# A change to a kernel

A Trainium2 kernel in Tile. Each change is traced through the code before it is run; then its result is given, and at the end why.

## The inputs

From the reference program:

~~~python
D_MODEL = 1024
BATCH = 1
SEQ = 256
DEPTH = 2
N_MIXERS = 4
N_HEADS = 4
HEAD_DIM = 64
MIX_WIDTH = N_HEADS * HEAD_DIM
D_FF = 2816
PLE_DIM = 256
NORM_EPS = 1e-6
NEG_BIG = -1e30
POS_BIG = 1e30
GATE_FLOOR = 1e-20
NSA_CMP_BLOCK = 32
NSA_CMP_STRIDE = 16
NSA_SEL_BLOCK = 64
NSA_TOP_N = 16
NSA_WINDOW = 512
NSA_Q_CHUNK = 64
NSA_CMP_HIDDEN = 128
NSA_WIDTHS = (MIX_WIDTH, HEAD_DIM, HEAD_DIM, HEAD_DIM, HEAD_DIM, HEAD_DIM, HEAD_DIM, 3 * N_HEADS)
HGRN_CHUNK = 32
HGRN_WIDTHS = (MIX_WIDTH, MIX_WIDTH, MIX_WIDTH, MIX_WIDTH)
RET_CHUNK = 64
RET_ROPE_BASE = 10000.0
RET_GN_EPS = 1e-5
RET_WIDTHS = (MIX_WIDTH, MIX_WIDTH, MIX_WIDTH, MIX_WIDTH)
RWKV_W_RANK = 64
RWKV_A_RANK = 64
RWKV_G_RANK = 128
RWKV_GN_EPS = 64e-5
RWKV_WIDTHS = (MIX_WIDTH, MIX_WIDTH, MIX_WIDTH, RWKV_W_RANK, RWKV_A_RANK, RWKV_G_RANK)
RWKV_IN = sum(RWKV_WIDTHS)
GROUP_WIDTHS = (sum(NSA_WIDTHS), sum(HGRN_WIDTHS), sum(RET_WIDTHS), RWKV_IN)
D_IN = sum(GROUP_WIDTHS)
~~~

The reference program's inputs, by name, type and shape:

~~~text
x: float32 [1, 256, 1024]
p: float32 [2, 1, 256, 256]
norm_mix: float32 [2, 1024]
w_in: float32 [2, 1024, 3724]
nsa_pos_k: float32 [2, 32, 64]
nsa_pos_v: float32 [2, 32, 64]
nsa_cmp_k1: float32 [2, 2048, 128]
nsa_cmp_k2: float32 [2, 128, 64]
nsa_cmp_v1: float32 [2, 2048, 128]
nsa_cmp_v2: float32 [2, 128, 64]
hgrn_lb_logits: float32 [2, 256]
hgrn_norm: float32 [2, 256]
ret_norm_g: float32 [2, 256]
ret_norm_b: float32 [2, 256]
rwkv_mu: float32 [2, 1024]
rwkv_w0: float32 [2, 256]
rwkv_w_up: float32 [2, 64, 256]
rwkv_a0: float32 [2, 256]
rwkv_a_up: float32 [2, 64, 256]
rwkv_g_up: float32 [2, 128, 256]
rwkv_k_k: float32 [2, 256]
rwkv_k_a: float32 [2, 256]
rwkv_r_k: float32 [2, 256]
rwkv_norm_g: float32 [2, 256]
rwkv_norm_b: float32 [2, 256]
w_branch: float32 [2, 4, 256, 1024]
w_gate: float32 [2, 4, 1024, 1024]
b_gate: float32 [2, 4, 1024]
w_out: float32 [2, 1024, 1024]
norm_ffn: float32 [2, 1024]
w_ffn_gate: float32 [2, 1024, 2816]
w_ffn_up: float32 [2, 1024, 2816]
w_ffn_down: float32 [2, 2816, 1024]
norm_ple: float32 [2, 1024]
w_ple_gate: float32 [2, 1024, 1024]
w_ple_proj: float32 [2, 256, 1024]
norm_final: float32 [1024]
~~~

## The kernel

This version passes the check below. Parts that the changes do not touch are left out, as marked.

~~~python
import contextlib
import math
import numpy as np
import concourse.bass as bass
import concourse.tile as tile
from concourse import mybir
import concourse._compat as _compat
def _quiet(msg, *args, **kwargs):
    kwargs.pop("level", None)
_compat.warn_once_per_call_stack = _quiet
_compat.log.warn_once_per_call_stack = _quiet
try:
    bass.log.warn_once_per_call_stack = _quiet
except Exception:
    pass
F32 = mybir.dt.float32
F32R = mybir.dt.float32r
BF = mybir.dt.bfloat16
I32 = mybir.dt.int32
AF = mybir.ActivationFunctionType
OP = mybir.AluOpType
AX = mybir.AxisListType
PS = bass.MemoryType.PSUM
P = 128
L = 2
T = 256
DM = 1024
DFF = 2816
NF = DFF // P
EPS = 1e-6
V_MIX, V_FFN, V_PLE, V_BG = 0, 8, 16, 24
V_HN, V_RG, V_RB, V_MU, V_W0, V_A0, V_KK, V_KA, V_RK, V_NG, V_NB, V_LB = 56, 58, 60, 62, 70, 72, 74, 76, 78, 80, 82, 84
V_NF = 88
NV = 96
S_VEC = 0
S_WAU, S_GUP, S_K2, S_V2, S_PK, S_PV = (NV + x for x in (0, 256, 512, 640, 704, 720))
NS = S_PV + 16
C_ID, C_COS, C_SIN, C_DEC = 0, 128, 384, 640
C_RM = C_DEC + 4 * 256
C_CM = C_RM + 256
C_SEL = C_CM + 32
C_BD = C_SEL + 2
C_CS = C_BD + 128
NC_ = C_CS + 32
C_XM = NC_
C_HM = C_XM + 384
C_CA = C_HM + 288
C_NM = C_CA + 32
NCALL = C_NM + 256
LEVELS = (1, 2, 4, 8, 16, 32)
QUADS = (1, 4, 16)
BUFS = {"A": 18, "B": 13, "U": 6, "T": 6, "Y0": 2, "Y1": 2, "Y2": 2, "Y3": 2, "M": 4}
WRAW, WSPL = 4, 3
PBUFS = {"pA": 2, "pB": 3, "mm": 3}
def shape_constants():
    c = np.zeros((P, NCALL), np.float32)
    a = np.arange(P)
    c[:, C_ID:C_ID + P] = np.eye(P)
    inv = 10000.0 ** (-np.arange(0, 64, 2, dtype=np.float64) / 64)
    ang = np.arange(T, dtype=np.float32)[None, :] * inv.astype(np.float32)[a % 32][:, None]
    c[:, C_COS:C_COS + T] = np.cos(ang.astype(np.float64))
    c[:, C_SIN:C_SIN + T] = np.sin(ang.astype(np.float64)) * np.where(a % 64 < 32, 1.0, -1.0)[:, None]
    lg = np.log(1.0 - np.exp2(-5.0 - np.arange(4, dtype=np.float64)))
    for h in range(4):
        for blk, (s0, t0) in enumerate(((0, 0), (0, P))):
            dp = (t0 + a)[None, :] - (s0 + a)[:, None]
            dec = np.where(dp >= 0, np.exp(np.maximum(dp, 0) * lg[h]), 0.0) * 0.125
            o = C_DEC + h * 256 + blk * P
            c[:, o:o + P] = dec
    s = (a % 64)[:, None]
    t = np.arange(64)[None, :]
    strict, incl = (s < t), (s <= t)
    c[:, C_RM:C_RM + 64] = strict
    c[:, C_RM + 64:C_RM + 128] = incl
    c[:, C_RM + 128:C_RM + 192] = incl
    c[:, C_RM + 192:C_RM + 256] = strict
    for i, m in enumerate(LEVELS):
        ok = (s // (2 * m) == t // (2 * m)) & (s % (2 * m) < m) & (t % (2 * m) >= m)
        c[:, C_XM + 64 * i:C_XM + 64 * (i + 1)] = ok
    sc = a % 64
    o = C_HM
    for m in QUADS:
        for b in range(16 // m):
            for n in (3, 2, 1):
                for w in range(n * m):
                    c[:, o] = (sc // (4 * m) == b) & (sc % (4 * m) // m == w // m)
                    o += 1
    c[:, C_NM:C_NM + P] = np.where(a[None, :] <= a[:, None], 0.0, -1e30)
    c[:, C_NM + P:C_NM + 2 * P] = c[:, C_NM:C_NM + P]
    for tc_ in range(2):
        n = np.arange(16)[None, :]
        ok = (n < 15) & (n * 16 + 31 <= (tc_ * P + a)[:, None])
        c[:, C_CA + 16 - 16 * tc_:C_CA + 32 - 16 * tc_] = np.where(ok, 0.0, -1e30)
        c[:, C_CM + 16 * tc_:C_CM + 16 * tc_ + 16] = ok
    c[:64, C_SEL] = 1.0
    c[64:, C_SEL + 1] = 1.0
    for q in range(4):
        for i in range(2):
            for n in range(15):
                c[32 * q + 16 * i + n, C_CS + 16 * i + n] = 1.0
                c[32 * q + 16 * i + 15, C_CS + 16 * i + n] = 1.0
    c[:64, C_BD:C_BD + 64] = 1.0
    c[64:, C_BD + 64:C_BD + 128] = 1.0
    return c
class Trunk:
    def __init__(self, nc, tc, ins, out):
        self.nc, self.tc, self.ins, self.out = nc, tc, ins, out
    def t(self, shape, tag, dt=F32, bufs=1):
        self.n += 1
        return self.act.tile(list(shape), dt, tag=tag, name=f"{tag}_{self.n}", bufs=bufs)
    def g(self, shape, stream=None, dt=F32):
        s = stream or self.stream
        return self.t(shape, s, dt, bufs=BUFS[s])
    def ps(self, shape, kind=None):
        kind = kind or "p" + self.stream
        self.n += 1
        return self.psp.tile(list(shape), F32, tag=kind, name=f"{kind}_{self.n}", bufs=PBUFS[kind])
    def run(self):
        tc = self.tc
        self.n = 0
        with (
            tc.tile_pool(name="const", bufs=1) as self.cst,
            tc.tile_pool(name="act", bufs=1) as self.act,
            tc.tile_pool(name="w", bufs=1) as self.wp,
            tc.tile_pool(name="ps", bufs=1, space=PS) as self.psp,
        ):
            self.body()
    @contextlib.contextmanager
    def lane(self, name, after=()):
        tc, p = self.tc, self.lanes
        tc.cur_priority = max([p[name]] + [p[a] for a in after])
        yield
        p[name] = tc.cur_priority
    def w_load(self, src, parts=1):
        nc = self.nc
        n = src.shape[-1]
        self.n += 1
        raw = self.wp.tile([P, 1024], F32, tag="wr", name=f"wr{self.n}", bufs=WRAW)
        hi = self.wp.tile([P, 1024], F32R, tag="wh", name=f"wh{self.n}", bufs=WSPL)
        lo = self.wp.tile([P, 1024], F32R, tag="wl", name=f"wl{self.n}", bufs=WSPL)
        self.wcount += 1
        e = nc.gpsimd if self.wcount % 4 == 3 else nc.vector
        if self.lo_plan:
            e = nc.gpsimd if self.lo_plan.pop(0) == "P" else nc.vector
        for i in range(0, n, n // parts):
            s = slice(i, i + n // parts)
            self.last_load = nc.sync.dma_start(raw[:, s], src[:, s])
            nc.scalar.activation(hi[:, s], raw[:, s], AF.Copy)
            e.tensor_sub(lo[:, s], raw[:, s], hi[:, s])
        return hi, lo
    def w_tiles(self, src, parts=1):
        tiles = []
        for g in src:
            hi, lo = self.w_load(g, parts)
            tiles += [(hi[:, i:i + P], lo[:, i:i + P]) for i in range(0, g.shape[-1], P)]
        return tiles
    def mm3(self, out, whi, wlo, xhi, xlo, start, stop):
        mm = self.nc.tensor.matmul
        mm(out, wlo, xhi, start=start, stop=False)
        mm(out, whi, xlo, start=False, stop=False)
        mm(out, whi, xhi, start=False, stop=stop)
    def mm2(self, out, w, x, start, stop):
        for q in (0, 64):
            self.nc.tensor.matmul(out[q:q + 64], w[:, q:q + 64], x, start=start, stop=stop, tile_position=(0, q),
                                  skip_group_check=True)
    def gemm_chunk(self, out, src, xs):
        k = 0
        for g in src:
            hi, lo = self.w_load(g)
            n = g.shape[-1] // P
            for i in range(n):
                s = slice(i * P, (i + 1) * P)
                self.mm3(out, hi[:, s], lo[:, s], xs[k][0], xs[k][1], k == 0, k == len(xs) - 1)
                k += 1
        assert k == len(xs)
    def gemm_pair(self, ps, srcs, xs, late=0):
        if not late:
            for c in range(2):
                self.gemm_chunk(ps[:, c], srcs[c], xs)
            return
        n = len(xs)
        w = [self.ahead.pop(0) if self.ahead else self.w_tiles(srcs[c]) for c in range(2)]
        for ks in (range(n - late), range(n - late, n)):
            for c in range(2):
                for k in ks:
                    hi, lo = w[c][k]
                    mm = self.nc.tensor.matmul
                    mm(ps[:, c], lo, xs[k][0], start=c == 0 and k == 0, stop=False, skip_group_check=True)
                    mm(ps[:, c], hi, xs[k][1], start=False, stop=False, skip_group_check=True)
                    mm(ps[:, c], hi, xs[k][0], start=False, stop=k == n - 1, skip_group_check=True)
    def pair(self, srcs, xs, late=0, kind="mm", split=False):
        if not split:
            ps = self.ps([P, 2, T], kind)
            self.gemm_pair(ps, srcs, xs, late)
            return [(0, ps)]
        parts = []
        for c, k in enumerate(("mm", "pA")):
            ps = self.ps([P, 1, T], k)
            self.gemm_chunk(ps[:, 0], srcs[c], xs)
            parts.append((c, ps))
        return parts
    def rsqrt(self, src, n, scale, add, mx=None):
        nc = self.nc
        x = self.t([P, n], f"rs_x{n}{self.stream}", bufs=2)
        if mx is None:
            nc.vector.tensor_scalar(x, src, scale, add, op0=OP.mult, op1=OP.add)
        else:
            nc.vector.tensor_scalar(x, src, mx, None, op0=OP.max)
        i = self.t([P, n], f"rs_i{n}{self.stream}", I32, bufs=2)
        nc.vector.tensor_scalar(i, x.bitcast(I32), -0.5, float(0x5F1FFFF9), op0=OP.mult, op1=OP.add)
        s = i.bitcast(F32)
        u = self.t([P, n], f"rs_u{n}{self.stream}", bufs=2)
        z = self.t([P, n], f"rs_z{n}{self.stream}", bufs=2)
        y = self.t([P, n], f"rs_y{n}{self.stream}", bufs=2)
        c = 0.703952253
        nc.vector.tensor_mul(u, x, s)
        nc.vector.tensor_mul(u, u, s)
        nc.vector.scalar_tensor_tensor(z, u, -2.38924456, s, op0=OP.add, op1=OP.mult)
        nc.vector.scalar_tensor_tensor(u, z, c * c, x, op0=OP.mult, op1=OP.mult)
        nc.vector.tensor_mul(u, u, z)
        nc.vector.tensor_scalar(z, z, -0.375 * c, None, op0=OP.mult)
        nc.vector.scalar_tensor_tensor(u, u, -10.0 / 3.0, u, op0=OP.add, op1=OP.mult)
        nc.vector.scalar_tensor_tensor(y, u, 5.0, z, op0=OP.add, op1=OP.mult)
        return y
    def h_done(self, ch, gcol, tag=None, first=False, part=None):
        nc = self.nc
        p, c = divmod(ch, 2)
        hc = self.h[:, ch]
        if gcol is not None:
            if c == 0:
                if tag is None:
                    self.xp[p] = (self.xh[:, ch:ch + 2, :], self.xl[:, ch:ch + 2, :])
                else:
                    self.xp[p] = (self.g([P, 2, T], tag[p], F32R), self.g([P, 2, T], tag[p], F32R))
            hi, lo = self.xp[p]
            nc.scalar.activation(hi[:, c], hc, AF.Copy, scale=gcol(ch))
            nc.vector.scalar_tensor_tensor(lo[:, c], hc, gcol(ch), hi[:, c], op0=OP.mult, op1=OP.subtract)
        if p < 3 and c == 0:
            return
        if (c == 0 or p < 3) and not (part and part.start):
            sq = self.sqr = self.g([P, 2, T], "B")
        sq = self.sqr
        if first:
            if c == 1:
                nc.gpsimd.tensor_mul(sq, self.h[:, ch - 1:ch + 1], self.h[:, ch - 1:ch + 1])
        elif p == 3:
            ts = part or slice(0, T)
            self.last_sq = nc.scalar.activation(sq[:, c, ts], hc[:, ts], AF.Square)
            if ts.stop < T:
                return
        else:
            nc.scalar.activation(sq, self.h[:, ch - 1:ch + 1], AF.Square)
        if p == 0:
            self.acc = sq
        elif p < 3 - (gcol is None):
            nc.gpsimd.tensor_add(self.acc, self.acc, sq)
        if p == 2:
            self.accs = [self.acc, sq] if gcol is None else [self.acc]
            for a in self.accs:
                nc.gpsimd.tensor_add(a[:, 0], a[:, 0], a[:, 1])
            self.accs = [a[:, 0] for a in self.accs]
        elif p == 3 and c == 1:
            self.accs += [sq[:, 0], sq[:, 1]]
            if gcol is not None:
                nc.gpsimd.tensor_add(sq[:, 0], sq[:, 0], sq[:, 1])
                self.accs.pop()
    def h_stat(self, last=False):
        nc = self.nc
        ps = self.ps([P, 512], "pB")
        n = len(self.accs)
        for i, a in enumerate(self.accs):
            for tc_ in range(2):
                nc.tensor.matmul(ps[:, tc_:tc_ + 1], a[:, tc_ * P:(tc_ + 1) * P], self.inv_dm,
                                 start=i == 0 and tc_ == 0, stop=i == n - 1, skip_group_check=True)
        self.rt = self.rsqrt(ps[:, 0:2], 2, 1.0, EPS)
        bc = self.ps([P, 512], "pB")
        for tc_ in range(2):
            nc.tensor.matmul(bc[:, tc_ * P:(tc_ + 1) * P], self.rt[:, tc_:tc_ + 1].to_broadcast([P, P]), self.ident,
                             start=True, stop=True)
        self.rstd_ps = bc[:, None, :T].to_broadcast([P, 2, T])
        if last:
            return
        self.rstd = self.t([P, T], "rstd")
        nc.scalar.activation(self.rstd, bc[:, :T], AF.Copy)
        self.rstd_b = self.rstd[:, None, :].to_broadcast([P, 2, T])
    def xs(self):
        return [(self.xp[k // 2][0][:, k % 2], self.xp[k // 2][1][:, k % 2]) for k in range(8)]
    def split(self, src, tag):
        hi = self.g([P, 2, T], tag, F32R)
        lo = self.g([P, 2, T], tag, F32R)
        self.nc.scalar.activation(hi, src, AF.Copy)
        self.nc.vector.tensor_sub(lo, src, hi)
        return [(hi[:, c], lo[:, c]) for c in range(2)]
    def in_pair(self, l, c0, late=0, kind="mm"):
        ps = self.ps([P, 2, T], kind)
        self.gemm_pair(ps, [[self.ins["w_fm"][l, c0 + c]] for c in range(2)], self.xs(), late)
        return ps
    def in_fm(self, l, c0):
        u = self.g([P, 2, T], "U")
        ps = self.in_pair(l, c0)
        self.nc.vector.tensor_mul(u, ps, self.rstd_b)
        return u
    def in_tm1(self, l):
        nc = self.nc
        ps = [self.ps([P, 512], "mm") for _ in range(2)]
        xs = self.xs()
        for g in range(4):
            hi, lo = self.w_load(self.ins["w_tm1"][l, g])
            for kk in range(2):
                k = 2 * g + kk
                s = slice(kk * 396, (kk + 1) * 396)
                for c in range(2):
                    ts = slice(c * P, (c + 1) * P)
                    self.mm3x(ps[c][:, :396], xs[k][0][:, ts], xs[k][1][:, ts], hi[:, s], lo[:, s], k == 0, k == 7)
        tm = self.t([P, 2, 396], "tm1")
# ... lines 316 to 318 left out
    def mm3x(self, out, xhi, xlo, whi, wlo, start, stop):
        mm = self.nc.tensor.matmul
        mm(out, xhi, wlo, start=start, stop=False)
        mm(out, xlo, whi, start=False, stop=False)
        mm(out, xhi, whi, start=False, stop=stop)
    def in_tm2(self, l):
        nc = self.nc
        ps = [self.ps([P, 512], "mm") for _ in range(2)]
        xs = self.xs()
        for g in range(2):
            hi, lo = self.w_load(self.ins["w_tm2"][l, g])
            for kk in range(4):
                k = 4 * g + kk
                s = slice(kk * 256, (kk + 1) * 256)
                for c in range(2):
                    ts = slice(c * P, (c + 1) * P)
                    self.mm3x(ps[c][:, :256], xs[k][0][:, ts], xs[k][1][:, ts], hi[:, s], lo[:, s], k == 0, k == 7)
        tm = self.t([P, 2, T], "tm2")
# ... lines 337 to 339 left out
    def head_norm(self, o, eps, center):
        nc = self.nc
        o4 = o.rearrange("p c (h e) -> p (c h) e", h=4)
        if center:
            s = self.t([P, 8], "ln_s" + self.stream, bufs=2)
            nc.vector.tensor_reduce(s, o4, axis=AX.X, op=OP.add)
            nc.vector.tensor_scalar(s, s, 1.0 / 64, None, op0=OP.mult)
            xc = self.g([P, 8, 64])
            nc.vector.tensor_sub(xc, o4, s[:, :, None].to_broadcast([P, 8, 64]))
        else:
            xc = o4
        sq = self.g([P, 8, 64])
        nc.scalar.activation(sq, xc, AF.Square)
        v = self.t([P, 8], "ln_v" + self.stream, bufs=2)
        nc.vector.tensor_reduce(v, sq, axis=AX.X, op=OP.add)
        r = self.rsqrt(v, 8, 1.0 / 64, eps)
        y = self.g([P, 2, T])
        nc.vector.tensor_mul(y.rearrange("p c (h e) -> p (c h) e", h=4), xc, r[:, :, None].to_broadcast([P, 8, 64]))
        return y
    def to_fm(self, y):
        ps = self.ps([P, 2, 2, P])
        for j in range(2):
            for c in range(2):
                self.nc.tensor.transpose(ps[:, j, c], y[:, c, j * P:(j + 1) * P], self.ident)
        return ps
    def silu2(self, z):
        nc = self.nc
        th = self.g([P, 2, T])
        nc.scalar.activation(th, z, AF.Tanh, scale=0.5)
        s = self.g([P, 2, T])
        nc.vector.scalar_tensor_tensor(s, th, 1.0, z, op0=OP.add, op1=OP.mult)
        return s
    def rwkv_in(self, l):
        nc = self.nc
        V = nc.vector
        v = lambda col: self.vec[l][:, col:col + 1]
        self.stream = "A"
        ums = []
        for p in (3, 1, 0, 2):
            u = self.g([P, 2, T + 1])
            nc.gpsimd.memset(u[:, :, 0:1], 0.0)
            ps = self.in_pair(l, 2 * p, 2 if p == 3 else 0, "pA" if p in (3, 1) else "mm")
            V.tensor_mul(u[:, :, 1:], ps, self.rstd_b)
            d = self.g([P, 2, T])
# ... lines 384 to 389 left out
    def rwkv(self, l, ums):
        nc = self.nc
        V = nc.vector
        v = lambda col: self.vec[l][:, col:col + 1]
        vh = lambda col: self.vech[l][:, col:col + 1]
        self.stream = "A"
        wg_, k_, r_, v_ = ums
        sm = self.sm[l]
        wl = self.g([P, T])
        nc.scalar.activation(wl[:64], wg_[:64, 0], AF.Tanh)
        sg = self.g([P, T])
        nc.scalar.activation(sg, wg_[:, 1], AF.Tanh, scale=0.5)
        V.tensor_scalar(sg, sg, 0.5, 0.5, op0=OP.mult, op1=OP.add)
        lw, ta, g_ = (self.g([P, 2, T]) for _ in range(3))
        zw = self.ps([P, 2, T])
        for j in range(2):
            nc.tensor.matmul(zw[:, j], sm[:64, S_WAU + j * P:S_WAU + (j + 1) * P], wl[:64], start=True, stop=True)
        for j in range(2):
            nc.scalar.activation(lw[:, j], zw[:, j], AF.Tanh, scale=0.5, bias=vh(V_W0 + j))
        za = self.ps([P, 2, T])
        for j in range(2):
            nc.tensor.matmul(za[:, j], sm[64:, S_WAU + j * P:S_WAU + (j + 1) * P], wg_[64:, 0], start=True, stop=True)
        for j in range(2):
            nc.scalar.activation(ta[:, j], za[:, j], AF.Tanh, scale=0.5, bias=vh(V_A0 + j))
        zg = self.ps([P, 2, T])
        for j in range(2):
            nc.tensor.matmul(zg[:, j], sm[:, S_GUP + j * P:S_GUP + (j + 1) * P], sg, start=True, stop=True)
        nc.scalar.activation(g_, zg, AF.Copy)
        cw = -0.5 * math.exp(-0.5)
        V.tensor_scalar(lw, lw, cw, cw, op0=OP.mult, op1=OP.add)
        b = self.g([P, 2, T])
        V.tensor_tensor_scan(b.rearrange("p j t -> p (j t)"), self.reset, lw.rearrange("p j t -> p (j t)"), 0.0,
                             op0=OP.mult, op1=OP.add)
        b4 = b.rearrange("p j (c t) -> p j c t", c=4)
        pt = self.g([P, 2, 4, 65])
        nc.gpsimd.memset(pt[:, :, :, 0:1], 1.0)
        for j in range(2):
            nc.scalar.activation(pt[:, j, :, 1:], b4[:, j], AF.Exp)
        ip = self.g([P, 2, T])
        nc.scalar.activation(ip, b, AF.Exp, scale=-1.0)
        sq = self.g([P, 2, T])
        for j in range(2):
            nc.scalar.activation(sq[:, j], k_[:, j], AF.Square, scale=v(V_KK + j))
        pk = self.ps([P, 512])
        for c in range(2):
            for j in range(2):
                nc.tensor.matmul(pk[:, 4 * c + 2 * j:4 * c + 2 * j + 2], sq[:, j, c * P:(c + 1) * P], self.hsel,
                                 start=True, stop=True)
        rn = self.rsqrt(pk[:, :8], 8, 1.0, 0.0, mx=1e-24)
        rb = self.ps([P, 2, T])
        for j in range(2):
            for c in range(2):
                for hp in range(2):
                    col = 4 * c + 2 * j + hp
                    nc.tensor.matmul(rb[hp * 64:hp * 64 + 64, j, c * P:(c + 1) * P],
                                     rn[:, col:col + 1].to_broadcast([P, 64]), self.ident,
                                     start=True, stop=True, tile_position=(0, hp * 64))
        kk = self.g([P, 2, T])
        m = self.g([P, 2, T])
        for j in range(2):
            V.scalar_tensor_tensor(kk[:, j], k_[:, j], v(V_KK + j), rb[:, j], op0=OP.mult, op1=OP.mult)
            V.tensor_scalar(m[:, j], ta[:, j], vh(V_KA + j), self.omka[l][:, j:j + 1], op0=OP.mult, op1=OP.add)
        kp = self.g([P, 2, T])
        nc.gpsimd.tensor_mul(kp, k_, m)
        b2 = self.g([P, 2, T])
        V.scalar_tensor_tensor(b2, ta, 1.0, kk, op0=OP.add, op1=OP.mult)
        bp = self.g([P, 2, T])
        for j in range(2):
            V.scalar_tensor_tensor(bp[:, j], r_[:, j], v(V_RK + j), kp[:, j], op0=OP.mult, op1=OP.mult)
        pb = self.ps([P, 2, T])
        nc.tensor.matmul(pb.rearrange("p j t -> p (j t)"), self.bd, bp.rearrange("p j t -> p (j t)"), start=True, stop=True)
        bon = self.g([P, 2, T])
        V.tensor_mul(bon, pb, v_)
        ar = [self.g([P, 2, 2, 2, 64]) for _ in range(2)]
        bk = [self.g([P, 2, 2, 2, 64]) for _ in range(2)]
        q4 = lambda x: x.rearrange("p j (c t) -> p j c t", c=4)
        for par in range(2):
            cs = slice(par, 4, 2)
            V.scalar_tensor_tensor(ar[par][:, :, :, par], q4(kk)[:, :, cs], -1.0, pt[:, :, cs, :64], op0=OP.mult, op1=OP.mult)
            V.tensor_mul(ar[par][:, :, :, 1 - par], q4(r_)[:, :, cs], pt[:, :, cs, 1:])
            V.scalar_tensor_tensor(bk[par][:, :, :, par], q4(b2)[:, :, cs], 0.5, q4(ip)[:, :, cs], op0=OP.mult, op1=OP.mult)
            nc.gpsimd.tensor_mul(bk[par][:, :, :, 1 - par], q4(kp)[:, :, cs], q4(ip)[:, :, cs])
        l1 = [self.g([P, 4, 128]) for _ in range(4)]
        bm = [self.g([P, 8, 64]) for _ in range(2)]
        for j in range(2):
            for hp in range(2):
                h = 2 * j + hp
                hr = slice(hp * 64, hp * 64 + 64)
                pa = self.ps([P, 4, 128])
                for c in range(4):
                    nc.tensor.matmul(pa[:, c], bk[c % 2][hr, j, c // 2].rearrange("p x t -> p (x t)"),
                                     ar[c % 2][hr, j, c // 2].rearrange("p x t -> p (x t)"), start=True, stop=True)
                for par in range(2):
                    br, kr = slice(par * 64, par * 64 + 64), slice(64 - par * 64, 128 - par * 64)
                    cs = slice(par, 4, 2)
                    mk = self.rmask[:, par * 128:(par + 1) * 128]
                    for x in range(2):
                        xc = slice((x ^ par) * 64, (x ^ par) * 64 + 64)
                        V.tensor_mul(bm[x][br, 2 * h:2 * h + 2], pa[br, cs, xc], mk[br, None, xc].to_broadcast([64, 2, 64]))
                    V.tensor_mul(l1[h][kr, cs], pa[kr, cs], mk[kr, None, :].to_broadcast([64, 2, 128]))
                    nc.scalar.activation(l1[h][br, cs], ar[par][hr, j].rearrange("p c x t -> p c (x t)"), AF.Copy)
        cd = bm[0]
        msk = lambda i: self.xmask[:, None, 64 * i:64 * i + 64].to_broadcast([P, 8, 64])
        f2 = lambda a: a.rearrange("p u t -> p (u t)")
        blocks = [(slice(64 * q, 64 * q + 64), un, (64 * q, 64 * q)) for un in range(8) for q in range(2)]
        xt = self.g([P, 8, 64])
        V.tensor_mul(xt, cd, msk(0))
        V.tensor_add(xt, xt, self.id64[:, None, :].to_broadcast([P, 8, 64]))
        x = self.g([P, 8, 64])
        V.transpose(f2(x), f2(xt))
        for i in range(1, 5):
# ... lines 501 to 503 left out
            for s, un, tp in blocks:
                nc.tensor.matmul(py[s, un], cm[s, un], x[s, un], start=True, stop=True, tile_position=tp)
            y = self.g([P, 8, 64])
            nc.scalar.activation(y, py, AF.Copy)
            pz = self.ps([P, 8, 64])
            for s, un, tp in blocks:
                nc.tensor.matmul(pz[s, un], xt[s, un], y[s, un], start=True, stop=True, tile_position=tp)
            xn = self.g([P, 8, 64])
            V.tensor_add(xn, pz, x)
            xtn = self.g([P, 8, 64])
            V.transpose(f2(xtn), f2(xn))
            x, xt = xn, xtn
        quads = [(q, un, slice(64 * q, 64 * q + 32), slice(64 * q + 32, 64 * q + 64)) for un in range(8) for q in range(2)]
        py = self.ps([P, 8, 32])
        for q, un, lo, up in quads:
            nc.tensor.matmul(py[up, un], cd[lo, un, 32:], x[lo, un, :32], start=True, stop=True,
                             tile_position=(64 * q, 64 * q + 32))
        y = self.g([P, 8, 32])
        nc.scalar.activation(y[32:64], py[32:64], AF.Copy)
        V.tensor_copy(y[96:], py[96:])
        pz = self.ps([P, 8, 32])
        for q, un, lo, up in quads:
            nc.tensor.matmul(pz[lo, un], y[up, un], xt[up, un, 32:], start=True, stop=True,
                             tile_position=(64 * q + 32, 64 * q))
        xf = xt
        nc.scalar.activation(xf[:32, :, 32:], pz[:32], AF.Copy)
# ... lines 530 to 534 left out
        for par in range(2):
            for cp in range(2):
                c = 2 * cp + par
                for j in range(2):
                    nc.tensor.matmul(pv[64 - par * 64:128 - par * 64, cp, j * P:(j + 1) * P],
                                     v_[:, j, c * 64:(c + 1) * 64], self.ident, start=True, stop=True,
                                     tile_position=(0, 64 - par * 64))
        for par in range(2):
            kr = slice(64 - par * 64, 128 - par * 64)
            nc.scalar.activation(r1[par][kr], pv[kr], AF.Copy)
            nc.scalar.activation(r2[par][kr], pv[kr], AF.Copy)
        bt = [self.g([P, 2, T]) for _ in range(2)]
        for cp in range(2):
            pt2 = self.ps([P, 2, T])
            for ci in range(2):
                for j in range(2):
                    nc.tensor.transpose(pt2[:, ci, j * P:(j + 1) * P],
                                        bk[ci][:, j, cp].rearrange("p x t -> p (x t)"), self.ident)
            nc.scalar.activation(bt[cp], pt2, AF.Copy)
        pc = self.t([P, 4, 4], "rw_pc")
        for hp in range(2):
# ... lines 556 to 559 left out
        for c in range(4):
            par, cp = c % 2, c // 2
            ar_, kr = slice(par * 64, par * 64 + 64), slice(64 - par * 64, 128 - par * 64)
            p1 = self.ps([P, 4, 64])
            for h in range(4):
# ... lines 565 to 568 left out
            for h in range(4):
                nc.tensor.matmul(p2[ar_, h], xf[ar_, 2 * h + cp], u0[ar_, h * 64:h * 64 + 64], start=True, stop=True,
                                 tile_position=(par * 64, par * 64))
            V.tensor_copy(r2[par][ar_, cp], p2[ar_].rearrange("p h e -> p (h e)"))
            if c < 3:
                p3 = self.ps([P, 4, 64])
                for h in range(4):
                    nc.tensor.matmul(p3[ar_, h], bt[cp][:, par, h * 64:h * 64 + 64], r2[par][:, cp, h * 64:h * 64 + 64],
                                     start=True, stop=True, tile_position=(0, par * 64))
                tmp = self.g([P, T])
                V.tensor_add(tmp[ar_], p3[ar_].rearrange("p h e -> p (h e)"), r1[par][ar_, cp])
# ... lines 580 to 599 left out
    def ret(self, l, tm, zs):
        nc = self.nc
        V = nc.vector
        self.stream = "B"
# ... lines 604 to 628 left out
    def tm_pv(self, sms, vt):
        mm = self.mm2
        po = self.ps([P, 2, T])
        for h in range(4):
            es = slice(h * 64, h * 64 + 64)
            a = sms[h]
            mm(po[:, 0, es], a[0], vt[:, 0, es], start=True, stop=True)
            mm(po[:, 1, es], a[1], vt[:, 0, es], start=True, stop=False)
            mm(po[:, 1, es], a[2], vt[:, 1, es], start=False, stop=True)
        return po
# ... lines 639 to 657 left out
    def hgrn(self, l, tm, zs):
        nc = self.nc
        V, G = nc.vector, nc.gpsimd
        self.stream = "B"
        fz, qz, gz = zs
        e = self.g([P, 2, T])
        V.tensor_scalar(e, fz, 0.0, None, op0=OP.min)
# ... lines 665 to 668 left out
        V.scalar_tensor_tensor(sg, sg, 1.0, e, op0=OP.add, op1=OP.mult)
# ... lines 670 to 679 left out
        V.scalar_tensor_tensor(q, th, 1.0, qz, op0=OP.add, op1=OP.mult)
        s2 = self.silu2(gz)
        cd = [self.g([P, 4, 64]) for hp in range(2)]
        at = [self.g([P, 2, 2, P]) for hp in range(2)]
        ato = self.g([P, 2, 2, P])
        for hp in range(2):
            G.memset(at[hp][64:, :, :, :64], 0.0)
        flat = lambda a: a.rearrange("p j t -> p (j t)")
        for hp in range(2):
# ... lines 689 to 729 left out
        for hp in range(2):
# ... lines 731 to 748 left out
        for hp in range(2):
# ... lines 750 to 756 left out
    def hgrn_blocks(self, hp, k, q, out):
        for jc in range(4):
            for x in range(2):
                ts = slice((jc % 2) * P + 64 * x, (jc % 2) * P + 64 * x + 64)
                self.nc.tensor.matmul(out[64 * x:64 * x + 64, jc], k[64 * hp:64 * hp + 64, jc // 2, ts], q(jc, x),
                                      start=True, stop=True, tile_position=(64 * hp, 64 * x))
    def nsa_in(self, l):
        nc = self.nc
        V = nc.vector
        sm = self.sm[l]
        rb = self.rstd
        lo, up = slice(0, 64), slice(64, 128)
        ps = self.in_pair(l, 16)
        kv = self.g([P, 16, 2, 16], "U")
        for i, src in ((0, lo), (1, up)):
# ... lines 772 to 779 left out
        for i, (src, dst) in enumerate(((lo, up), (up, lo))):
# ... lines 781 to 783 left out
        ps = self.in_pair(l, 14)
        V.scalar_tensor_tensor(q, ps, 0.125, self.rstd_b, op0=OP.mult, op1=OP.mult)
# ... lines 786 to 802 left out
    def nsa_hid(self, l, hz, ksw):
        nc = self.nc
        V = nc.vector
# ... lines 806 to 814 left out
        V.scalar_tensor_tensor(hid, th, 1.0, pt, op0=OP.add, op1=OP.mult)
# ... lines 816 to 821 left out
    def nsa(self, l, tm, vc, ksw, q):
        nc = self.nc
        self.stream = "B"
# ... lines 825 to 829 left out
        for step in "ssTsTpsTTp":
            if step == "s":
                es.append(self.nsa_scores(len(es), ksw, q))
            elif step == "T":
                ts.append(self.nsa_turn(*es[len(ts)]))
            else:
                j = len(ts) // 2 - 1
                po = self.nsa_pv(tm, vc, ts[2 * j:])
# ... lines 838 to 840 left out
    def nsa_scores(self, h, ksw, q):
        nc = self.nc
        V, G = nc.vector, nc.gpsimd
        mm = nc.tensor.matmul
        j, hr = h // 2, slice((h % 2) * 64, (h % 2) * 64 + 64)
        pa, pb = self.ps([P, 2, 2, P]), self.ps([P, 512])
        pf = pa.rearrange("p x b t -> p (x b t)")
# ... lines 848 to 853 left out
        mm(pf[:, 256:], self.identb, self.nmx[:, 32:], start=False, stop=True, skip_group_check=True)
        mx = self.t([P, 2, 3], "ns_mx", bufs=2)
        cs = (slice(0, 16), slice(272, 288))
        V.tensor_reduce(mx[:, 1, 1:3], pa.rearrange("p x b t -> p b x t"), axis=AX.XY, op=OP.max)
        V.tensor_reduce(mx[:, 0, 1:3], pb[:, 16:272].rearrange("p (b t) -> p b t", b=2), axis=AX.X, op=OP.max)
        for c in range(2):
            V.tensor_reduce(mx[:, c, 0:1], pb[:, cs[c]], axis=AX.X, op=OP.max)
        V.tensor_scalar(mx, mx, -1.0, None, op0=OP.mult)
        sums = self.t([P, 2, 3], "ns_sum", bufs=2)
        ea = self.g([P, 2, 2, P])
        eb = self.g([P, 288])
        for br in range(2):
            nc.scalar.activation(ea[:, :, br], pa[:, :, br], AF.Exp, bias=mx[:, 1, 1 + br:2 + br],
                                 accum_out=sums[:, 1, 1 + br:2 + br])
            s = slice(16 + br * P, 16 + (br + 1) * P)
            nc.scalar.activation(eb[:, s], pb[:, s], AF.Exp, bias=mx[:, 0, 1 + br:2 + br],
                                 accum_out=sums[:, 0, 1 + br:2 + br])
        for c in range(2):
            nc.scalar.activation(eb[:, cs[c]], pb[:, cs[c]], AF.Exp, bias=mx[:, c, 0:1], accum_out=sums[:, c, 0:1])
        cf = self.t([P, 2, 3], "ns_cf", bufs=2)
        V.reciprocal(cf, sums)
        V.tensor_mul(cf, cf, self.gt.rearrange("p c (b h) -> p c b h", b=3)[:, :, :, h])
        ec = self.ec[h % 2]
        for c in range(2):
            V.scalar_tensor_tensor(ec[:, c, :16], eb[:, cs[c]], cf[:, c, 0:1], self.cmul[:, 16 * c:16 * c + 16],
                                   op0=OP.mult, op1=OP.mult)
        G.tensor_mul(ea, ea, cf[:, 1, None, 1:3, None].to_broadcast([P, 2, 2, P]))
        e2 = eb[:, 16:272].rearrange("p (b t) -> p b t", b=2)
        G.tensor_mul(e2, e2, cf[:, 0, 1:3, None].to_broadcast([P, 2, P]))
        return ea, e2, ec
    def nsa_turn(self, ea, e2, ec):
        nc = self.nc
        p1, p2 = self.ps([P, 2, 2, P]), self.ps([P, 4, P])
        for br in range(2):
            nc.tensor.transpose(p1[:, br, 0], e2[:, br], self.ident)
            nc.tensor.transpose(p1[:, br, 1], ea[:, 0, br], self.ident)
        for br in range(2):
            nc.tensor.transpose(p2[:, br], ea[:, 1, br], self.ident)
        for c in range(2):
            nc.tensor.transpose(p2[:, 2 + c], ec[:, c], self.ident)
        ta = self.g([P, 2, 2, P])
        tb = self.g([P, 4, P])
# ... lines 896 to 898 left out
    def nsa_pv(self, tm, vc, ts):
        po = self.ps([P, T])
        steps = [(tm[:, 0, 0:64], lambda a, b: a[:, 0], 0), (tm[:, 0, 64:128], lambda a, b: a[:, 1], 0),
                 (vc, lambda a, b: b[:, 2:4].rearrange("p c t -> p (c t)"), 0),
                 (tm[:, 1, 0:64], lambda a, b: b[:, 0], P), (tm[:, 1, 64:128], lambda a, b: b[:, 1], P)]
        for i, (w, f, o) in enumerate(steps):
            for hp in range(2):
                self.nc.tensor.matmul(po[hp * 64:hp * 64 + 64, o:], w, f(*ts[hp]), start=i == 0, stop=i == 4,
                                      tile_position=(0, hp * 64), skip_group_check=True)
        return po
    def setup(self):
        nc, cst = self.nc, self.cst
        self.inv_dm = cst.tile([P, 1], F32, name="inv_dm")
        nc.vector.memset(self.inv_dm, 1.0 / DM)
        w = cst.tile([P, 1], F32, name="first")
        nc.scalar.activation(w, self.inv_dm, AF.Copy)
        z = cst.tile([P, P], BF, name="zeros")
        nc.vector.memset(z, 0.0)
        ps = self.ps([P, P], "mm")
        for _ in range(48):
            nc.tensor.matmul(ps, z, z, start=True, stop=True)
        self.c = c = cst.tile([P, NC_], F32, name="cst")
        self.h = cst.tile([P, 8, T], F32, name="h")
        self.sm = [cst.tile([P, NS], F32, name=f"sm{l}") for l in range(L)]
        nc.scalar.dma_start(self.sm[0][:, :NV], self.ins["small"][0][:, :NV])
        self.ahead = []
        for p in range(3):
            nc.sync.dma_start(self.h[:, 2 * p:2 * p + 2], self.ins["x"][:, 2 * p:2 * p + 2])
            if p == 0:
                self.ahead.append(self.w_tiles([self.ins["w_fm"][0, 6]], 2))
        nc.scalar.dma_start(c[:, :P], self.ins["consts"][:, :P])
        self.vec = [s[:, S_VEC:S_VEC + NV] for s in self.sm]
        self.xh = cst.tile([P, 8, T], F32R, name="xh")
        self.xl = cst.tile([P, 8, T], F32R, name="xl")
        self.ident = c[:, C_ID:C_ID + P]
    def setup_late(self):
        nc, cst, c = self.nc, self.cst, self.c
        with self.tc.issue_after(self.last_load.ins):
            nc.sync.dma_start(self.sm[0][:, NV:], self.ins["small"][0][:, NV:])
            nc.sync.dma_start(c[:, P:], self.ins["consts"][:, P:NC_])
            nc.sync.dma_start(self.sm[1], self.ins["small"][1])
        self.cos, self.sin = c[:, C_COS:C_COS + T], c[:, C_SIN:C_SIN + T]
        self.dec = c[:, C_DEC:C_DEC + 1024].rearrange("p (h b t) -> p h b t", h=4, b=2)
        self.rmask = c[:, C_RM:C_RM + 256]
        w = self.g([P, 384], "B")
        with self.tc.issue_after(self.last_load.ins):
            nc.sync.dma_start(w, self.ins["consts"][:, C_XM:C_XM + 384])
        self.xmask = cst.tile([P, 384], BF, name="xmask")
        nc.gpsimd.tensor_copy(self.xmask, w)
        self.hmask = cst.tile([P, 3, 96], mybir.dt.uint8, name="hmask")
        w = self.g([P, 288], "B")
        with self.tc.issue_after(self.last_load.ins):
            nc.sync.dma_start(w, self.ins["consts"][:, C_HM:C_HM + 288])
        nc.gpsimd.tensor_copy(self.hmask.rearrange("p i t -> p (i t)"), w)
        self.cmul = c[:, C_CM:C_CM + 32]
        self.hsel = c[:, C_SEL:C_SEL + 2]
        self.bd = c[:, C_BD:C_BD + P]
        self.csel = c[:, C_CS:C_CS + 32].rearrange("p (i n) -> p i n", i=2)
        self.id64 = cst.tile([P, 64], F32, name="id64")
        for q in range(2):
            nc.vector.tensor_copy(self.id64[64 * q:64 * q + 64], c[64 * q:64 * q + 64, C_ID + 64 * q:C_ID + 64 * q + 64])
        self.identb = cst.tile([P, P], BF, name="identb")
        nc.vector.tensor_copy(self.identb, self.ident)
        self.nmx = cst.tile([P, 288], BF, name="nmx")
        w = self.g([P, 288], "B")
        with self.tc.issue_after(self.last_load.ins):
            nc.sync.dma_start(w, self.ins["consts"][:, C_CA:C_CA + 288])
        nc.vector.tensor_copy(self.nmx, w)
        rs = cst.tile([P, 8, 64], BF, name="reset")
        nc.gpsimd.memset(rs, 1.0)
        nc.gpsimd.memset(rs[:, :, 0:1], 0.0)
        self.reset = rs.rearrange("p c t -> p (c t)")
        self.ec = [cst.tile([P, 2, P], F32, name=f"ec{i}") for i in range(2)]
        for e in self.ec:
            nc.gpsimd.memset(e, 0.0)
        self.vech, self.omka = [], []
        for l in range(L):
            vh = cst.tile([P, NV], F32, name=f"vech{l}")
            nc.vector.tensor_scalar(vh, self.vec[l], 0.5, None, op0=OP.mult)
            self.vech.append(vh)
            om = cst.tile([P, 2], F32, name=f"omka{l}")
            nc.vector.tensor_scalar(om, vh[:, V_KA:V_KA + 2], -1.0, 1.0, op0=OP.mult, op1=OP.add)
            self.omka.append(om)
        lg = self.vec[0][:, V_LB:V_LB + 4]
        w = cst.tile([P, 16], F32, name="lbw")
        mx, e, s, pr, lb, om = w[:, 0:2], w[:, 2:6], w[:, 6:8], w[:, 8:12], w[:, 12:16], cst.tile([P, 4], F32, name="omlb")
        nc.vector.tensor_max(mx, lg[:, 0:2], lg[:, 2:4])
        for l in range(L):
            nc.vector.tensor_sub(e[:, 2 * l:2 * l + 2], lg[:, 2 * l:2 * l + 2], mx)
        nc.scalar.activation(e, e, AF.Exp)
        nc.vector.tensor_add(s, e[:, 0:2], e[:, 2:4])
        nc.vector.reciprocal(s, s)
# ... lines 991 to 998 left out
    def body(self):
        self.wcount = 0
        self.lo_plan = []
        self.xp = [None] * 4
        self.stream = "B"
        self.lo_plan = list("VVVVP")
        self.setup()
        for p in range(4):
            for c in range(2):
                self.h_done(2 * p + c, lambda c: self.vec[0][:, V_MIX + c:V_MIX + c + 1], first=True)
            if p == 2:
                self.ahead.append(self.w_tiles([self.ins["w_fm"][0, 7]], 2))
# ... lines 1011 to 1019 left out
        for p in range(4):
            o = self.g([P, 2, T], "B")
            for cs in (slice(0, 1), slice(1, 2)) if p == 0 else (slice(0, 2),):
                self.nc.vector.tensor_mul(o[:, cs], hn[p][:, cs], self.rstd_ps[:, cs])
                self.nc.sync.dma_start(self.out[:, 2 * p + cs.start:2 * p + cs.stop], o[:, cs])
    def gates(self, l, m):
        ths = []
        for p in range(4):
            ps = self.ps([P, 2, T], "mm")
            self.gemm_pair(ps, [[self.ins["w_gate"][l, 8 * m + 2 * p + c]] for c in range(2)], self.xs())
            th = self.g([P, 2, T], "T")
            self.nc.vector.tensor_mul(th, ps, self.rstd_b)
            for c in range(2):
                col = V_BG + 8 * m + 2 * p + c
                self.nc.scalar.activation(th[:, c], th[:, c], AF.Tanh, scale=0.5, bias=self.vech[l][:, col:col + 1])
            ths.append(th)
        return ths
    def branch(self, l, m, ths, ys):
        V, merged = self.nc.vector, self.merged
        for half in range(2):
            hi, lo = self.w_load(self.ins["w_branch"][l, m, half])
            for pp in range(2):
                p = 2 * half + pp
                ps = self.ps([P, 2, T], "mm")
                for c in range(2):
                    for k in range(2):
                        s = slice(((2 * pp + c) * 2 + k) * P, ((2 * pp + c) * 2 + k + 1) * P)
                        self.mm3(ps[:, c], hi[:, s], lo[:, s], ys[k][0], ys[k][1], k == 0, k == 1)
                if merged[p] is None:
                    merged[p] = self.g([P, 2, T], "M")
                    V.scalar_tensor_tensor(merged[p], ths[p], 1.0, ps, op0=OP.add, op1=OP.mult)
                else:
                    V.scalar_tensor_tensor(ths[p], ths[p], 1.0, ps, op0=OP.add, op1=OP.mult)
                    self.nc.gpsimd.tensor_add(merged[p], merged[p], ths[p])
    def layer(self, l):
        nc = self.nc
        V, G = nc.vector, nc.gpsimd
        ins = self.ins
        v = lambda col: self.vec[l][:, col:col + 1]
        vh = lambda col: self.vech[l][:, col:col + 1]
        self.merged = [None] * 4
        lane = self.lane
# ... lines 1062 to 1149 left out
                    (G if ha[p] == 'P' else V).tensor_add(hc, dc, hc)
# ... lines 1151 to 1153 left out
    def residual(self, src, xs, gcol, tag=None):
        V = self.nc.vector
        for p in range(4):
            for c, ps in self.pair([src(2 * p + c) for c in range(2)], xs, 2 if p == 0 and len(xs) == 8 else 0, split=p == 3):
                n = ps.shape[1]
                hc = self.h[:, 2 * p + c:2 * p + c + n]
                V.scalar_tensor_tensor(hc, ps, 0.5, hc, op0=OP.mult, op1=OP.add)
                for i in range(n):
                    self.h_done(2 * p + c + i, gcol, tag)
        self.h_stat()
def _fm(w):
    k, n = w.shape
    return w.reshape(k // P, P, n // P, P).transpose(2, 1, 0, 3).reshape(n // P, P, k)
def _fm4(w):
    return w.reshape(2, P, 2, 4, P).transpose(2, 1, 3, 0, 4).reshape(2, P, 1024)
def _act(a):
    return a.T.reshape(-1, P, a.shape[0]).transpose(1, 0, 2)
def layouts(i):
    A = {k: np.asarray(v) for k, v in i.items()}
# ... lines 1173 to 1207 left out
        for col, n in ((S_PK, "nsa_pos_k"), (S_PV, "nsa_pos_v")):
# ... lines 1209 to 1213 left out
        for col, n in vcols:
# ... lines 1215 to 1221 left out
def kernel(**inputs):
# ... lines 1223 to 1227 left out
    for k, a in lay.items():
        arrays[f"in_{k}_dram"] = a
        aps[k] = nc.dram_tensor(f"in_{k}_dram", a.shape, mybir.dt.from_np(a.dtype), kind="ExternalInput").ap()
    out = nc.dram_tensor("out_0_dram", (P, 8, T), F32, kind="ExternalOutput").ap()
# ... lines 1232 to 1237 left out
~~~

## The check

Each version is built for the chip and then run in the instruction-level simulator with its race detector on. The run must end, and the outputs must be finite and agree with the reference within bounds. A version can fail by a data race, a semaphore race, a deadlock, NaN or inf, wrong values, a read of memory that it has not written, or a refusal by the build. The simulator fills memory that was never written with NaN and refuses most reads of bytes that still belong to an earlier tile. Tile gives a tile its slot at its first write; tiles of one tag take their slots in the order in which the code first writes them, while other ready work may be reordered; a deadlock over slots is found when the kernel is built. The race detector takes semaphore waits and drains, with what follows from them, as order. Queue order serves between TensorE's matmuls and transposes, except in the row-tile case below; on another engine it does not order a compute instruction's write after an earlier compute instruction's read, whatever the distance. It also counts as data races, when nothing orders them, two engines on one PSUM bank and 32-partition quadrant, reads included; two matmuls from different row tiles of one tiling mode into one bank and quadrant; and two Pool instructions in which different Q7 cores both read or both write the same 16 partitions, the cores being counted from each operand's start partition. A wait on an engine's compute instruction covers its earlier compute instructions. Most reads of SBUF or PSUM bytes last written under another tensor's name are refused, padding included.

## Change 1, to the kernel above

~~~diff
--- before.py
+++ after.py
@@ -39,7 +39,8 @@
 C_RM = C_DEC + 4 * 256
 C_CM = C_RM + 256
 C_SEL = C_CM + 32
-C_BD = C_SEL + 2
+C_SL = C_SEL + 32
+C_BD = C_SL + 128
 C_CS = C_BD + 128
 NC_ = C_CS + 32
 C_XM = NC_
@@ -94,6 +95,9 @@
         c[:, C_CM + 16 * tc_:C_CM + 16 * tc_ + 16] = ok
     c[:64, C_SEL] = 1.0
     c[64:, C_SEL + 1] = 1.0
+    for q in range(4):
+        c[32 * q, C_SL:C_SL + 64] = 1.0
+        c[32 * q + 1, C_SL + 64:C_SL + 128] = 1.0
     for q in range(4):
         for i in range(2):
             for n in range(15):
@@ -201,17 +205,14 @@
         return parts
     def rsqrt(self, src, n, scale, add, mx=None):
         nc = self.nc
-        x = self.t([P, n], f"rs_x{n}{self.stream}", bufs=2)
+        new = lambda tag, dt=F32: self.g([P, n], dt=dt) if n > 8 else self.t([P, n], f"rs_{tag}{n}{self.stream}", dt, bufs=2)
+        x, i, u, z, y = new("x"), new("i", I32), new("u"), new("z"), new("y")
         if mx is None:
             nc.vector.tensor_scalar(x, src, scale, add, op0=OP.mult, op1=OP.add)
         else:
             nc.vector.tensor_scalar(x, src, mx, None, op0=OP.max)
-        i = self.t([P, n], f"rs_i{n}{self.stream}", I32, bufs=2)
         nc.vector.tensor_scalar(i, x.bitcast(I32), -0.5, float(0x5F1FFFF9), op0=OP.mult, op1=OP.add)
         s = i.bitcast(F32)
-        u = self.t([P, n], f"rs_u{n}{self.stream}", bufs=2)
-        z = self.t([P, n], f"rs_z{n}{self.stream}", bufs=2)
-        y = self.t([P, n], f"rs_y{n}{self.stream}", bufs=2)
         c = 0.703952253
         nc.vector.tensor_mul(u, x, s)
         nc.vector.tensor_mul(u, u, s)
@@ -430,20 +431,14 @@
         sq = self.g([P, 2, T])
         for j in range(2):
             nc.scalar.activation(sq[:, j], k_[:, j], AF.Square, scale=v(V_KK + j))
-        pk = self.ps([P, 512])
-        for c in range(2):
-            for j in range(2):
-                nc.tensor.matmul(pk[:, 4 * c + 2 * j:4 * c + 2 * j + 2], sq[:, j, c * P:(c + 1) * P], self.hsel,
-                                 start=True, stop=True)
-        rn = self.rsqrt(pk[:, :8], 8, 1.0, 0.0, mx=1e-24)
+        pk = self.ps([P, P])
+        groups = [(32 * (2 * j + c), j, slice(c * P, (c + 1) * P)) for j in range(2) for c in range(2)]
+        for q, j, cs in groups:
+            nc.tensor.matmul(pk[q:q + 32], self.hsel, sq[:, j, cs], start=True, stop=True, tile_position=(0, q))
+        rn = self.rsqrt(pk, P, 1.0, 0.0, mx=1e-24)
         rb = self.ps([P, 2, T])
-        for j in range(2):
-            for c in range(2):
-                for hp in range(2):
-                    col = 4 * c + 2 * j + hp
-                    nc.tensor.matmul(rb[hp * 64:hp * 64 + 64, j, c * P:(c + 1) * P],
-                                     rn[:, col:col + 1].to_broadcast([P, 64]), self.ident,
-                                     start=True, stop=True, tile_position=(0, hp * 64))
+        for q, j, cs in groups:
+            nc.tensor.matmul(rb[:, j, cs], self.sel[q:q + 32], rn[q:q + 32], start=True, stop=True, tile_position=(q, 0))
         kk = self.g([P, 2, T])
         m = self.g([P, 2, T])
         for j in range(2):
@@ -951,7 +946,8 @@
             nc.sync.dma_start(w, self.ins["consts"][:, C_HM:C_HM + 288])
         nc.gpsimd.tensor_copy(self.hmask.rearrange("p i t -> p (i t)"), w)
         self.cmul = c[:, C_CM:C_CM + 32]
-        self.hsel = c[:, C_SEL:C_SEL + 2]
+        self.hsel = c[:, C_SEL:C_SEL + 32]
+        self.sel = c[:, C_SL:C_SL + P]
         self.bd = c[:, C_BD:C_BD + P]
         self.csel = c[:, C_CS:C_CS + 32].rearrange("p (i n) -> p i n", i=2)
         self.id64 = cst.tile([P, 64], F32, name="id64")
~~~

### Trace

1. The diff, hunk by hunk.
- Constants offsets: `C_SEL` grows from 2 to 32 columns, a new `C_SL` of 128 columns follows, and `C_BD`, `C_CS`, `NC_`, `C_XM` onward shift by 158.
- `shape_constants`: rows `32*q` get ones in `C_SL:C_SL+64`, rows `32*q+1` in `C_SL+64:C_SL+128`.
- `rsqrt`: the five temporaries are created up front; for `n > 8` they come from the stream tag through `self.g` (tag "A", 18 slots, in `rwkv`).
- `rwkv`: `pk` becomes `[P, P]` on tag "pA", written by four matmuls with `tile_position=(0, q)`; `rsqrt` runs on 128 columns; `rb` `[P, 2, T]` on tag "pA" is written by four matmuls with `tile_position=(q, 0)`.
- `setup_late`: `hsel` widens to 32 columns; `sel` is a new view of `c`.

2. Offsets. `C_DEC` = 640, `C_RM` = 1664, `C_CM` = 1920, `C_SEL` = 1952, `C_SL` = 1984, `C_BD` = 2112, `C_CS` = 2240, `NC_` = 2272. The old `NC_` was 1954 + 128 + 32 = 2114, so `c` grows by 158 × 4 = 632 bytes a partition. The other pools cannot be totalled from the printed lines, so no space sum is formed. Every printed user names the offsets symbolically.

3. Who writes `hsel` and `sel` before their first read? `nc.sync.dma_start(c[:, P:], self.ins["consts"][:, P:NC_])` fills columns 128 to 2271 under the name `cst`. `hsel` spans 1952 to 1983 and `sel` 1984 to 2111, both inside. The host array begins as `np.zeros`, so columns 2 to 31 of `hsel` hold real zeros. How `layouts` passes the constants is left out.

4. The `pk` loop. `groups` is (q, j, c) = (0,0,0), (32,0,1), (64,1,0), (96,1,1). Each matmul has lhsT `hsel` [128, 32], rhs `sq[:, j, cs]` [128, 128] and output `pk[q:q+32]` [32, 128]. The operands start at partition 0 and the output at q, which agrees with `tile_position=(0, q)`. All four share row tile 0 and write quadrants 0, 1, 2, 3 of one bank. The Trainium skill, page "PSUM — Partial Sum Buffer", says different column tiles may use one bank together on disjoint partitions. Each `start=True` clears bits only in its own quadrant and overwrites. All 128 × 128 elements get written, so the read by `rsqrt` finds no unwritten bytes.

5. Do the zero rows produce NaN or inf? Row q holds the sum over partitions 0 to 63, row q+1 the sum over 64 to 127, rows q+2 to q+31 hold 0. `tensor_scalar(x, src, mx, None, op0=OP.max)` lifts zeros to 1e-24, so `s` is about 1e12. Then `u = x*s` is about 1e-12, `u*s` about 1, `z` about 1e12, `z*c*c*x` about 1e-12, times `z` about 1, and `y` about 1e12. All are finite in fp32. In the `rb` product these rows meet zero rows of `sel`, and 0 × 1e12 is 0.

6. The operands in `rsqrt`. The first op reads PSUM once and writes SBUF on VectorE; the rest have SBUF inputs starting at partition 0. `new("i", I32)` passes `dt=I32` to `self.g`, whose signature accepts it. `h_stat` calls with n = 2 and `head_norm` with n = 8, and both keep the small tags.

7. Are 18 slots of tag "A" enough? Live at the `rsqrt` call: `k_`, `r_`, `v_` (read later by `kk`, `bp`, `bon`), `ta`, `g_`, `pt`, `ip`: seven, if `ums` are tag "A" tiles, which the omitted lines of `rwkv_in` decide. `wg_`, `wl`, `sg`, `lw`, `b` and `sq` have had their last readers. Adding x, i, u, z, y makes twelve. Each temporary is [128, 128] × 4 B = 512 B, below the [P, 2, T+1] tile that sizes the tag. After `rb`, all five are dead before `ar`, `bk`, `l1`, `bm` build the later peak. No printed line forms a slot cycle.

8. Values of `rb`. For group q, `rb[m, j, t] = sum_k sel[q+k, m] * rn[q+k, t]`. For m < 64 only k = 0 contributes, giving the norm of head half 0; for m ≥ 64 only k = 1. That equals the old broadcast of column `4*c + 2*j + hp`, so the arithmetic holds. `sel[q:q+32]` and `rn[q:q+32]` both start at partition q, matching the row position q. Each output is 128 columns, within one bank.

9. Which PSUM bytes do the four `rb` matmuls hit? `rb = self.ps([P, 2, T])` is 2 × 256 × 4 = 2048 bytes a partition, exactly one bank. The trips:
- q = 0: row tile 0, bytes 0 to 511, partitions 0 to 127.
- q = 32: row tile 32, bytes 512 to 1023, partitions 0 to 127.
- q = 64: row tile 64, bytes 1024 to 1535, partitions 0 to 127.
- q = 96: row tile 96, bytes 1536 to 2047, partitions 0 to 127.
All four use the same tiling mode, K = 32 by M = 128, and each covers all four quadrants of that bank. The same PSUM page says different row tiles cannot access one bank at the same time, that software must synchronise them, and that disjoint columns of one bank and quadrant still collide.

10. Does anything order these four? The loop is `for q, j, cs in groups: nc.tensor.matmul(rb[:, j, cs], self.sel[q:q + 32], rn[q:q + 32], start=True, stop=True, tile_position=(q, 0))`, four TensorE instructions back to back. Their column ranges are disjoint. Their only new input is `rn`, finished by one VectorE instruction before the first; a wait on it precedes all four and separates none. No instruction of another engine stands between them, and no drain is written. What remains is queue order, which the check does not accept across row tiles. The pair q = 0 and q = 32 is therefore unordered on one bank and quadrant.

11. Do the existing row-tiled matmuls contradict this? In `blocks`, tile (0, 0) writes partitions 0 to 63 and tile (64, 64) writes 64 to 127, so different row tiles meet different quadrants. In `quads`, row 0 writes 32 to 63 and row 64 writes 96 to 127. `zw` and `za` use separate PSUM tiles for rows 0 and 64. The removed `rb` block used row position 0 throughout. None of these has the overlap of step 9.

12. Removed waits and neighbours. The old block waited on `sq`, on `rn`, and on the "pA" slot; the new one has the same dependencies through `pk`, `rn` and `rb`. "pA" has two slots: `pk` is released after the first `rsqrt` op, and `rb` after the two `kk` writes. The TensorE instruction before `rb` in this stream targets `pk`, a different tile, and is ordered through `rn`. The `start=True` of each later `rb` matmul clears bits, not data, and nothing accumulates there.

13. Weighing. Offsets, finiteness and values close on printed lines; initialisation and slot counts rest partly on left-out lines of `layouts` and `rwkv_in`. The build has a small chance of refusing the 632 extra bytes, which cannot be summed here. The conflict in step 10 depends on no schedule: four row tiles of one mode write every quadrant of one bank with only queue order between them. The forecast is a data race, met in `rwkv` of layer 0 at the second `rb` matmul.

Verdict before the run: it fails with a data race (chance of passing: 6 in 100).

### Result

The version failed with a data race.

~~~text
PsumBankConflict: PSUM bank conflict (core 0): PE WRITE(pA_59_572) and the earlier PE WRITE(pA_59_572) both use PSUM bank 6, partitions 0-31, and nothing orders them: the earlier instruction is PE instruction #482 and engine PE is only synchronized with PE instructions through #460. PSUM collision: two Tensor Engine matmuls from different row tiles (stationary operands at SBUF partitions 0 and 32, tiling mode 32x128) write the same PSUM bank quadrant (partitions 0-127 and 0-127) without ordering. The PE array runs different row tiles of one tiling mode concurrently; on trn2 this is NRT error 1004 (PSUM_COLLISION) at 4 or more fp32 columns per matmul and silently wrong sums at 1-2 columns.
Prior Instruction I-573 :  PE Matmult wait:S[DVE_49]>=92 out=[dt.float32@pA_59_572_set:[[512, 128], [1, 128]]] in=[dt.float32@A_58_561_set:[[128, 32], [1, 128]], dt.float32@cst_122_set+1984:[[2272, 32], [1, 128]]] start_tensor_calc=True stop_tensor_calc=True tile_size=(32, 128) tile_position=(0, 0) 
Current Instruction I-574 :  PE Matmult out=[dt.float32@pA_59_572_set+128:[[512, 128], [1, 128]]] in=[dt.float32@A_58_561_set+4096:[[128, 32], [1, 128]], dt.float32@cst_122_set+74688:[[2272, 32], [1, 128]]] start_tensor_calc=True stop_tensor_calc=True tile_size=(32, 128) tile_position=(32, 0) 
~~~

## Trying a fix

Steps 9 and 10 found this: I-573 and I-574 are the `rb` matmuls at `tile_position` (0, 0) and (32, 0), both writing bank 6 in `pA_59_572`. Each row tile needs its own PSUM tile, with `kk` reads freeing the slots; pre-loading more selectors would cost SBUF.

~~~diff
--- before.py
+++ after.py
@@ -437,11 +437,11 @@
             nc.tensor.matmul(pk[q:q + 32], self.hsel, sq[:, j, cs], start=True, stop=True, tile_position=(0, q))
         rn = self.rsqrt(pk, P, 1.0, 0.0, mx=1e-24)
-        rb = self.ps([P, 2, T])
-        for q, j, cs in groups:
-            nc.tensor.matmul(rb[:, j, cs], self.sel[q:q + 32], rn[q:q + 32], start=True, stop=True, tile_position=(q, 0))
         kk = self.g([P, 2, T])
         m = self.g([P, 2, T])
-        for j in range(2):
-            V.scalar_tensor_tensor(kk[:, j], k_[:, j], v(V_KK + j), rb[:, j], op0=OP.mult, op1=OP.mult)
+        for q, j, cs in groups:
+            rb = self.ps([P, P])
+            nc.tensor.matmul(rb, self.sel[q:q + 32], rn[q:q + 32], start=True, stop=True, tile_position=(q, 0))
+            V.scalar_tensor_tensor(kk[:, j, cs], k_[:, j, cs], v(V_KK + j), rb, op0=OP.mult, op1=OP.mult)
+        for j in range(2):
             V.tensor_scalar(m[:, j], ta[:, j], vh(V_KA + j), self.omka[l][:, j:j + 1], op0=OP.mult, op1=OP.add)
         kp = self.g([P, 2, T])
~~~

Two live `rb` tiles occupy different banks. The third matmul waits for the `kk` read of the first, the fourth for that of the second, so different row tiles never share a bank unordered. PSUM stays at 8 banks, no slot cycle forms, and the four `kk` writes cover the whole tile. What remains is a fault in later work that the stop hid, such as the wider constants or a left-out user of `hsel`. A pass is likely. Chance of passing: 86 in 100.

The patched version passed the check.

The run confirms that separate `rb` tiles end the collision; the patched version was not run on a chip. The patch cures the fault and keeps all four row tiles. It gives up overlap: with two "pA" slots, the last two matmuls wait for earlier `kk` reads, and `kk` takes four writes. Another place is `self.sel`: zero-padded 128-row selectors would keep every matmul in row tile 0.

## Why change 1 failed

The deciding rule comes from the message and from the Trainium skill, "PSUM — Partial Sum Buffer": different row tiles of one tiling mode must not access the same bank and quadrant together unless software orders them. The removed `rb` matmuls were safe because all had row position 0.

A chip would be harmed (not run): the message and that page give error 1004 at 4 or more fp32 columns, and these matmuls write 128.

The trace in hindsight. Steps 9 and 10 decided it. The message names the forecast pair, rows 0 and 32, and confirms step 2: offset +1984 and row length 2272; 74688 = 32 × 2272 + 1984.

One detail of step 7 is false: the largest printed tile of tag "A" is `pt`, `[P, 2, 4, 65]`, at 2080 bytes a partition, not the `[P, 2, T + 1]` tile at 2056. The 512-byte temporaries are below both, so the step's conclusion stands.

The result settles two doubts: the build accepted the 632 extra bytes (steps 2, 13) and found no slot deadlock on tag "A" (step 7). Step 7 rested on left-out lines of `rwkv_in`, step 3 on `layouts`. The failing run stopped before any output could test steps 5 and 8; the patched version keeps the same `pk` matmuls, `hsel`, `sel` and `mx=1e-24`, and its outputs passed.

To carry over. When a change gives matmuls different row positions in `tile_position`, list bank and quadrants for each output: two row tiles of one tiling mode on the same bank and quadrant collide even at disjoint columns, unless a wait or a drain separates them or each has its own PSUM tile.
